# A change to a kernel

A Trainium2 kernel in raw Bass. Each change is traced through the code before it is run; then its result is given, and at the end why.

## The inputs

From the reference program:

~~~python
D_MODEL = 1024
BATCH = 1
SEQ = 2048
DEPTH = 1
CHUNK = 64
D_MIX = D_MODEL
HEAD_DIM = 64
D_ATTN = D_MIX // 2
N_Q_HEADS = D_ATTN // HEAD_DIM
N_KV_HEADS = 2
Q_PER_KV = N_Q_HEADS // N_KV_HEADS
WINDOW = 128
WINDOW_CHUNKS = WINDOW // CHUNK
ROPE_THETA = 500000.0
ROPE_DIM = HEAD_DIM // 4
D_CONV = D_MIX - D_ATTN
CONV_WIDTH = 31
D_FF = 2816
FFN_CONV_WIDTH = 3
LN_EPS = 1e-5
ALPHA = (2.0 * DEPTH) ** 0.25
BETA = (8.0 * DEPTH) ** -0.25
Q_END = N_Q_HEADS * HEAD_DIM
K_END = Q_END + N_KV_HEADS * HEAD_DIM
V_END = K_END + N_KV_HEADS * HEAD_DIM
D_IN = V_END + 2 * D_CONV
MAX_POS_OFFSET = 100000
kernel_name = "hymba_conformer_swa_sink_convffn_deepnorm"
_drawn_inputs = setup_inputs
def setup_inputs(seed: int = 0) -> dict:
    key = jax.random.key(seed)
    ks = jax.random.split(key, 20)
    f32 = jnp.float32
    L = DEPTH
    def nrm(k, shape, scale):
        return jax.random.normal(k, shape, f32) * scale
    x = jax.random.normal(ks[0], (BATCH, SEQ, D_MODEL), f32)
    offsets = jax.random.randint(ks[1], (BATCH, 1), 0, MAX_POS_OFFSET, dtype=jnp.int32)
    positions = offsets + jnp.arange(SEQ, dtype=jnp.int32)[None, :]
    in_ln_g = 1.0 + nrm(ks[2], (D_MODEL,), 0.02)
    in_ln_b = nrm(ks[3], (D_MODEL,), 0.02)
    col_scale = jnp.concatenate([jnp.ones((K_END,), f32),
                                 jnp.full((V_END - K_END,), BETA, f32),
                                 jnp.ones((D_IN - V_END,), f32)])
    w_in = nrm(ks[4], (L, D_MODEL, D_IN), D_MODEL ** -0.5) * col_scale
    sinks = nrm(ks[5], (L, N_Q_HEADS), 0.5)
    conv_w = nrm(ks[6], (L, CONV_WIDTH, D_CONV), CONV_WIDTH ** -0.5)
    conv_b = nrm(ks[7], (L, D_CONV), 0.02)
    conv_ln_g = 1.0 + nrm(ks[8], (L, D_CONV), 0.02)
    conv_ln_b = nrm(ks[9], (L, D_CONV), 0.02)
    w_o = nrm(ks[10], (L, D_MIX, D_MODEL), BETA * D_MIX ** -0.5)
    ln1_g = 1.0 + nrm(ks[11], (L, D_MODEL), 0.02)
    ln1_b = nrm(ks[12], (L, D_MODEL), 0.02)
    w_up = nrm(ks[13], (L, D_MODEL, 2 * D_FF), D_MODEL ** -0.5)
    ffn_conv_w = nrm(ks[14], (L, FFN_CONV_WIDTH, 2 * D_FF), FFN_CONV_WIDTH ** -0.5)
    ffn_conv_b = nrm(ks[15], (L, 2 * D_FF), 0.02)
    w_down = nrm(ks[16], (L, D_FF, D_MODEL), BETA * D_FF ** -0.5)
    ln2_g = 1.0 + nrm(ks[17], (L, D_MODEL), 0.02)
    ln2_b = nrm(ks[18], (L, D_MODEL), 0.02)
    return {"x": x, "positions": positions, "in_ln_g": in_ln_g, "in_ln_b": in_ln_b,
            "w_in": w_in, "sinks": sinks, "conv_w": conv_w, "conv_b": conv_b,
            "conv_ln_g": conv_ln_g, "conv_ln_b": conv_ln_b, "w_o": w_o,
            "ln1_g": ln1_g, "ln1_b": ln1_b, "w_up": w_up, "ffn_conv_w": ffn_conv_w,
            "ffn_conv_b": ffn_conv_b, "w_down": w_down, "ln2_g": ln2_g, "ln2_b": ln2_b}
def setup_inputs(seed=0):
    import zlib
    import numpy as np
    out = dict(_drawn_inputs(seed))
    spreads = {}
    factors = {'in_ln_b': 2.818,
     'sinks': 64.0,
     'conv_b': 6.649,
     'conv_ln_g': 8.0,
     'conv_ln_b': 21.428,
     'ln1_g': 2.698,
     'ln1_b': 2.759,
     'ffn_conv_b': 6.421,
     'ln2_g': 8.2,
     'ln2_b': 8.342}
    for name, (base, spread) in spreads.items():
        noise = np.random.default_rng([zlib.crc32(name.encode()), seed]).standard_normal(out[name].shape)
        drawn = base * np.exp(spread * noise) if base else spread * noise
        out[name] = __import__('jax').numpy.asarray(drawn.astype(out[name].dtype))
    for name, factor in factors.items():
        out[name] = (out[name] * factor).astype(out[name].dtype)
    return out
~~~

## The kernel

This version passes the check below. Parts that the changes do not touch are left out, as marked.

~~~python
from contextlib import ExitStack
import numpy as np
import concourse.bass as bass
from concourse import mybir
F32 = mybir.dt.float32
F32R = mybir.dt.float32r
I32 = mybir.dt.int32
ALU = mybir.AluOpType
ACT = mybir.ActivationFunctionType
AX = mybir.AxisListType
P = 128
SEQ = 2048
D = 1024
HEAD = 64
# ... lines 15 to 17 left out
DC = 512
TAPS = 31
HALO = TAPS - 1
LEAD = HALO // 2
ETAPS, OTAPS = LEAD + 1, LEAD
FOLD = SEQ // 2
REACH = LEAD + FOLD
PIECES = ((0, FOLD // 2), (FOLD // 2, FOLD // 2 + 1))
# ... lines 26 to 29 left out
ROT = HEAD // 4
ROPE_THETA = 500000.0
ALPHA = 2.0 ** 0.25
KT = D // P
NT = SEQ // P
BLK = 512
NB = SEQ // BLK
RB = BLK // P
CT = DC // P
# ... lines 39 to 48 stand in the diff
PAR_LNG = PAR_CB + CT
PAR_LNB = PAR_LNG + CT
PAR_FTAPS = PAR_LNB + CT
PAR_FB = PAR_FTAPS + 2 * FT * FTAPS
PAR_SINK = PAR_FB + 2 * FT
PAR_N = PAR_SINK + NKV * 4
CON_ID, CON_ROT, CON_ONES, CON_FREQ = 0, P, 2 * P, 3 * P
CON_N = 3 * P + 4
# ... lines 57 to 64 left out
        self.sem, self.eng, self.base, self.n = sem, eng, 0, 0
# ... lines 66 to 69 left out
    def wait(self, n=None):
# ... lines 71 to 80 left out
def phase_project(nc, x, positions, ln_g, ln_b, w_tiles, par, con, h_scr, qkv_scr, conv_scr, trig_scr):
    ctx = ExitStack()
    with ctx:
        def sb(name, shape, dt=F32):
            return ctx.enter_context(nc.sbuf_tensor(name, shape, dt))
        used = []
# ... lines 87 to 103 stand in the diff
        g_bc, b_bc = gb[:, 0:D], gb[:, D:2 * D]
        part, both = gb[:, 0:FOLD + 1], gb[:, REACH + 1:REACH + 1 + REACH]
        ident = sb("a_ident", [P, P])
        taps = sb("a_taps", [P, CT, TAPS])
        cbias = sb("a_cbias", [P, CT])
        ctaps, cbias2 = sb("a_ctaps", [P, CT, ETAPS]), sb("a_cbias2", [P, CT])
        stat = sb("a_stat", [P, RB, 2, 6])
        mv = sb("a_mv", [P, RB, 2])
        vs = sb("a_vs", [P, 5, RB])
        veps, root, inv, tmp, rstd = (vs[:, k, :] for k in range(5))
        nmr = sb("a_nmr", [P, RB])
        ang, turns, freq = sb("a_ang", [P, P]), sb("a_turns", [P, P]), sb("a_freq", [P, 4])
        trig = sb("a_trig", [P, 3, P])
        pos = sb("a_pos", [P, P], I32)
        half_pi = sb("a_half_pi", [P, 1])
        mm = [ctx.enter_context(nc.psum_tensor(f"a_mm{k}", [P, BLK], F32)) for k in range(4)]
        acc = ctx.enter_context(nc.psum_tensor("a_acc", [P, SEQ], F32))
        tp = [acc[:, k * D:(k + 1) * D].rearrange("p (k t) -> p k t", k=KT) for k in range(2)]
        con_ld, par_ld = sem("a_con_ld"), sem("a_par_ld")
# ... lines 123 to 128 stand in the diff
        whi_ok, wlo_ok = sem("a_whi"), sem("a_wlo")
        mm_ok, mm_free = sem("a_mm"), sem("a_mm_free")
        pad_ok, glu_ok = sem("a_pad"), sem("a_glu")
        conv_ok, conv_free, dve_seq = sem("a_conv"), sem("a_conv_free"), sem("a_dve")
        stats_seen, prod_ok, part_ok = sem("a_stats_seen"), sem("a_prod"), sem("a_part")
        q_st = [sem(f"a_q_st{s}") for s in range(2)]
        c_st = [sem(f"a_c_st{s}") for s in range(2)]
        pos_ld, ang_seq, ang_ok, trig_ok, trig_st = (sem("a_" + n) for n in ("pos_ld", "ang_seq", "ang", "trig", "trig_st"))
        half_pi_ok, ctaps_ok = sem("a_half_pi_ok"), sem("a_ctaps_ok")
        block = ctx.enter_context(nc.Block())
        def tap_of(j, k):
            return taps[:, bass.ds(j, 1), k:k + 1].rearrange("p o t -> p (o t)")
        def phases(slot, n):
# ... lines 142 to 147 stand in the diff
            for r in range(RB):
                sp.dma_start(xs[:, r, :], x[bass.ts(r, P), :]).then_inc(x_ld[r], 16)
            sp.dma_start(g_bc, row_to_all(ln_g)).then_inc(par_ld, 16)
# ... lines 151 to 195 stand in the diff
            def take_gate(e, k, bank):
# ... lines 197 to 239 stand in the diff
            nc.scalar.activation(trig[:, 1, :], ang[:], ACT.Sin).then_inc(trig_ok, 1)
            nc.scalar.activation(trig[:, 2, :], ang[:], ACT.Sin, scale=-1.0).then_inc(trig_ok, 1)
            act.wait_ge(trig_ok, 3)
            act.dma_start(trig_scr.rearrange("c f (t q) -> (f t) c q", t=NT), trig[:, :, :]).then_inc(trig_st, 16)
            for r in range(RB):
                act.wait_ge(h_st[r], 16 * NB)
            act.sem_inc(conv_free, 32)
            def tap_products(j, at):
                for i in range(at * OTAPS * NP // 8, (at + 1) * OTAPS * NP // 8):
                    k, c = divmod(i, NP)
                    first, size = PIECES[c]
                    if i == 0:
                        act.wait_ge(glu_ok, NB * j + (NB + 1))
                        act.wait_ge(conv_ok, j + 1)
                    if k:
                        act.wait_ge(part_ok, (OTAPS - 1) * NP * j + (i - NP + 1))
# ... lines 256 to 283 stand in the diff
                            act.wait_ge(conv_ok, j)
                        take_a(NB * i + n, j % 2, n, n)
                        tap_products(j - 1, n)
                    elif kind == "gate":
                        take_gate(NB * i + n, NB * j + n, n)
                        tap_products(j - 1, NB + n)
# ... lines 290 to 299 stand in the diff
            act.wait_ge(trig_st, 16)
        @block.gpsimd
# ... lines 302 to 340 stand in the diff
                    k, c = divmod(i, NP)
                    first, size = PIECES[c]
                    if k == 0:
                        continue
                    pool.wait_ge(prod_ok, OTAPS * NP * j + (i + 1))
                    if k > 1:
# ... lines 347 to 363 stand in the diff
            STEPS = 2 * RB + RB + 4
            def stats(n, r):
                chain.base, chain.n = n * STEPS, 2 * r
                dve.wait_ge(x_ld[r], n * 16 + 16)
                for a in range(2):
                    chain.inc(nc.vector.bn_stats(stat[:, r, a, :], xs[:, r, a * BLK:(a + 1) * BLK]))
            def block_stats(n):
                chain.wait()
                dve.sem_inc(stats_seen, 1)
                for r in range(RB):
                    chain.inc(nc.vector.bn_aggr(mv[:, r, :], stat[:, r, :, :].rearrange("p a s -> p (a s)")))
                chain.wait()
                nc.vector.tensor_scalar(veps, mv[:, :, 1], EPS, None, ALU.add).then_inc(veps_ok, 1)
                dve.wait_ge(root_ok, n + 1)
                chain.inc(nc.vector.reciprocal(inv, root))
                dve.wait_ge(veps_ok, n + 1)
                refine_rstd(nc, chain, rstd, veps, inv, tmp)
                chain.wait()
                nc.vector.scalar_tensor_tensor(out=nmr[:], in0=mv[:, :, 0], scalar=-1.0, in1=rstd, op0=ALU.mult,
                                               op1=ALU.mult).then_inc(nmr_ok, 1)
# ... lines 384 to 421 stand in the diff
            seq.wait()
            seq.inc(nc.vector.tensor_scalar(ang[:], ang[:], freq[:, 0:1], None, ALU.mult))
            seq.wait()
            seq.inc(nc.vector.tensor_scalar(turns[:], ang[:], 1 / TWO_PI, ROUND, ALU.mult, ALU.add))
            seq.wait()
            seq.inc(nc.vector.tensor_scalar(turns[:], turns[:], ROUND, None, ALU.subtract))
# ... lines 428 to 440 left out
            with dve.Fori(0, CT) as j:
# ... lines 442 to 447 left out
                dve.wait_ge(glu_ok, NB * j + (NB + 1))
# ... lines 449 to 454 left out
                for k in range(1, ETAPS):
# ... lines 456 to 459 left out
                    chain.inc(nc.vector.scalar_tensor_tensor(out=mixed, in0=both[:, k:k + FOLD], scalar=flat(ctaps[:, bass.ds(j, 1), k:k + 1]),
                                                             in1=mixed, op0=ALU.mult, op1=ALU.add))
                to = conv_out[:, bass.ds(j % 2, 1), :].rearrange("p o (m f) -> p f (o m)", f=2)
# ... lines 463 to 467 left out
                chain.inc(nc.vector.tensor_tensor(to[:, 1, :], mixed, part[:, 1:], ALU.subtract))
                chain.wait()
                assert chain.n == OPS
                nc.vector.tensor_tensor(to[:, 1, :], to[:, 1, :], even, ALU.subtract).then_inc(conv_ok, 1)
# ... lines 472 to 515 stand in the diff
        nc.gpsimd.sem_clear(range(nums[0], nums[-1] + 1))
class Tile:
    def __init__(self, i, k):
        self.t, self.slot, self.nth = 2 * i + k, k % 2, i + k // 2
    def tokens(self):
        return bass.ts(self.t, P) if isinstance(self.t, int) else bass.ds(self.t * P, P)
def after(eng, sem, value):
    if not isinstance(value, int) or value > 0:
# ... lines 524 to 535 left out
P1, P5, P6, P4, P7, P2, P3 = range(7)
SPAN = SEQ // 2
HK = KT // 2
# ... lines 539 to 541 left out
BANK = {Q1: 0, Q2: 0, Q6: 1, Q7: 2, Q4: 2, Q5: 3, Q3: 3}
POS = {Q1: 0, Q7: 1, Q6: 2, Q5: 3, Q2: 4, Q4: 5, Q3: 6}
# ... lines 544 to 558 left out
def phase_rest(nc, trig_scr, par, con, w_o, ln1_g, ln1_b, h_scr, qkv_scr, conv_scr, h1T_scr, w_tiles, act_scr, w_down, ln_g, ln_b, h1_scr, out):
    ctx, mix, up = ExitStack(), ExitStack(), ExitStack()
    with ctx:
        def sb(name, shape, dt=F32, home=up):
            return home.enter_context(nc.sbuf_tensor(name, shape, dt))
        def ps(name, shape, home=up):
            return home.enter_context(nc.psum_tensor(name, shape, F32))
        def sem(name):
            return ctx.enter_context(nc.semaphore(name))
        def msb(name, shape, dt=F32):
            return mix.enter_context(nc.sbuf_tensor(name, shape, dt))
        def mps(name, shape):
            return mix.enter_context(nc.psum_tensor(name, shape, F32))
# ... lines 572 to 595 left out
        ident, ones = msb("m_ident", [P, P]), msb("m_ones", [P, P])
# ... lines 597 to 629 left out
        centre_ok, square_ok, cy_ok, cn_ok, gate_ok, gate_exp_ok, swish_ok = (sem("m_" + n) for n in ("centre", "square", "cy", "cn", "gate", "gate_exp", "swish"))
        conv_hi_ok, conv_lo_ok, attn_hi_ok, attn_lo_ok = (sem("m_" + n) for n in ("conv_hi", "conv_lo", "attn_hi", "attn_lo"))
        vw_ok, shift_ok, exp_ok, inv_ok, prob_ok, probT_ok = (sem("m_" + n) for n in ("vw", "shift", "exp", "inv", "prob", "probT"))
        resid_ok, mlv_ok, ly_ok, norm_ok, scaled_ok, h1_ok, h1T_ok = (sem("m_" + n) for n in ("resid", "mlv", "mly", "norm", "scaled", "h1", "h1T"))
# ... lines 634 to 636 left out
        PAD = FTAPS - 1
# ... lines 638 to 640 left out
        w_raw = sb("u_w_raw", [P, 2, KT, P])
        w_sum = sb("u_w_sum", [P, 3, HK, P])
        u2 = sb("u_u2", [P, BLK])
        w_hi = sb("u_w_hi", [P, 7, HK, P], F32R)
        w_lo = sb("u_w_lo", [P, 7, HK, P], F32R)
# ... lines 646 to 650 left out
        bias = sb("u_bias", [P, 2 * FT])
        mm = [ps(f"u_mm{b}", [P, BLK]) for b in range(4)]
        y = ps("u_y", [P, 2, SPAN])
        g, odd = gy[:, 0, :], gy[:, 1, :]
        early = z[:, :, PAD:].rearrange("p m (k t) -> p m k t", k=HK // 2)
        spare = gy[:, :, :].rearrange("p m t -> p (m t)").rearrange("p (k t) -> p k t", k=HK)
        w_ld = sem("u_w_ld")
        b11_ld, b12_ld, b22_ld, b21_ld = (sem("u_" + n) for n in ("b11_ld", "b12_ld", "b22_ld", "b21_ld"))
        diff_ok, t4_ok = sem("u_diff"), sem("u_t4")
        rhi_ok, rlo_ok, sum_ok, whi_ok, wlo_ok = (sem("u_" + n) for n in ("rhi", "rlo", "sum", "whi", "wlo"))
        mm_ok = sem("u_mm")
# ... lines 662 to 669 left out
        PAIRS = NT // 2
# ... lines 671 to 676 left out
        h1 = sb("d_h1", [P, 2, BLK], F32, ctx)
# ... lines 678 to 680 left out
        g_bc, b_bc = sb("d_g", [P, D], F32, ctx), sb("d_b", [P, D], F32, ctx)
# ... lines 682 to 689 left out
        h1_ld, row_ld, out_st = sem("d_h1_ld"), sem("d_row_ld"), sem("d_out_st")
# ... lines 691 to 693 left out
        left_ok, right_ok = sem("d_left"), sem("d_right")
        dc21_ok, dc22_ok, dc11_ok, dc12_ok = sem("d_c21"), sem("d_c22"), sem("d_c11"), sem("d_c12")
        ln_seq, dsum_ok, mean_ok, ssq_ok, lv_ok, ls_ok, gain_ok, out_ok = (sem("d_" + n) for n in ("ln_seq", "sum", "mean", "ssq", "lv", "ls", "gain", "out"))
        block = ctx.enter_context(nc.Block())
        LO, HI = 0, 1
        FIRST, SECOND = slice(0, BLK), slice(BLK, D)
# ... lines 700 to 702 left out
        def tile_of(half, i):
            return 2 * (i // RB) * RB + half * RB + i % RB
        PIECES = {P1: [(0, 0)], P5: [(0, 1)], P6: [(1, 1)], P4: [(1, 0)], P7: [(1, 1), (0, 1)], P2: [(1, 0)], P3: [(1, 1)]}
        FIRST_PIECE = [HALF * (ph + (ph > P7)) for ph in range(7)]
        def piece(ph, k, which=0):
# ... lines 708 to 710 left out
        LN_ORDER = [(HI, i) for i in range(PAIRS)] + [(LO, i) for i in range(PAIRS)]
# ... lines 712 to 806 left out
        def bodies(eng, body, last=1):
            def at(t):
                return Tile(t // 2, t % 2) if 0 <= t < NT else None
# ... lines 810 to 911 left out
            def at(t):
                return Tile(t // 2, t % 2) if 0 <= t < NT else None
# ... lines 914 to 1145 left out
            def weights_hi(st, s):
                if not st.opens():
                    act.wait_ge(mm_ok, made(st.plus(-1), s))
                if s in (Q5, Q6, Q7, Q3):
                    act.wait_ge(sum_ok, 4 * st.i + {Q5: 1, Q6: 2, Q7: 3, Q3: 4}[s])
                else:
                    act.wait_ge(w_ld, 16 * st.i + 16)
                nc.scalar.copy(w_hi[:, s, :, :], left_of(s)).then_inc(whi_ok, 1)
# ... lines 1154 to 1426 left out
        def _(dve):
            def weights_lo(st, s):
                dve.wait_ge(whi_ok, split(st, s))
                nc.vector.tensor_tensor(w_lo[:, s, :, :], left_of(s), w_hi[:, s, :, :].bitcast(F32), ALU.subtract).then_inc(wlo_ok, 1)
# ... lines 1431 to 1746 left out
            nc.vector.tensor_tensor(spare, spare, stage[:, 2, :, :], ALU.subtract).then_inc(t4_ok, 1)
# ... lines 1748 to 1774 left out
        def _(pe):
            def product(st, s, fresh):
                pe.wait_ge(wlo_ok, split(st, s))
                if fresh is not None:
                    pe.wait_ge(rlo_ok, 7 * fresh + FORMS[fresh].index(s) + 1)
                if s in FRESH:
                    after(pe, {Q1: c11_ok, Q6: u2_ok, Q7: c21_ok, Q5: c12_ok}[s], st.i)
                else:
                    pe.wait_ge({Q2: p1_ok, Q4: u3_ok, Q3: c22_ok}[s], st.i + 1)
                for k in range(HK):
                    for w, part in ((w_hi, HI_PART), (w_hi, LO_PART), (w_lo, HI_PART)):
                        last = nc.tensor.matmul(mm[BANK[s]][:], w[:, s, k, :], forms[:, POS[s], part, k, :],
                                                start=(s in FRESH and k == 0 and w is w_hi and part == HI_PART),
                                                stop=(k == HK - 1 and w is w_lo), skip_group_check=s not in FRESH)
                last.then_inc(mm_ok, 1)
# ... lines 1790 to 1814 left out
            def turn_values(n):
                pe.wait_ge(vc_ld[n.slot], n.nth * 32 + 32)
# ... lines 1817 to 1850 left out
            def turn_rows(q):
                pe.wait_ge(h1_ok, q.t + 1)
                pe.wait_ge(conv_lo_ok, q.t + 3 if not isinstance(q.t, int) else min(q.t + 3, NT))
# ... lines 1854 to 1911 left out
            product(opening, Q4, 0)
            product(opening, Q3, 0)
            step(Step(0, 1, 0))
            with pe.Fori(1, HALF - 1) as n:
# ... lines 1916 to 1920 left out
            with pe.Fori(HALF, FT - 1) as n:
                step(Step(n, 1, 1))
                step(Step(n, 2, 1))
# ... lines 1924 to 1934 stand in the diff
                    load_rows(sp, u + 2)
# ... lines 1936 to 1945 stand in the diff
            half, i = LN_ORDER[NT - 1]
            sp.wait_ge(out_ok, NT + 1)
            sp.dma_start(out[0, rows(half, i), SECOND], total[:, half, i, SECOND]).then_inc(out_st, 16)
        @block.gpsimd
        def _(pool):
            for ph in (P5, P6, P4, P7):
# ... lines 1952 to 1954 left out
        @block.scalar
        def _(act):
            def take(u):
                ph, i = divmod(u, PAIRS)
                if ph == P1:
# ... lines 1960 to 1965 left out
                    nc.scalar.copy(total[:, LO, i, FIRST], dy[u % BANKS][:]).then_inc(dp1_ok, 1)
                if ph == P5:
                    act.wait_ge(y_ok, u + 1)
                    nc.scalar.copy(total[:, HI, i, SECOND], dy[u % BANKS][:]).then_inc(p5_ok, 1)
            def row_of(n):
                half, i = LN_ORDER[n]
                return total[:, half, i, :]
            def row_sums(n):
                half, i = LN_ORDER[n]
                act.wait_ge(right_ok if half == HI else dc12_ok, i + 1)
# ... lines 1976 to 1981 left out
                nc.scalar.activation(unused[:], row_of(n), ACT.Identity, accum_out=row_sum[:]).then_inc(dsum_ok, 1)
            def row_squares(n):
# ... lines 1984 to 1987 left out
                nc.scalar.activation(unused[:], row_of(n), ACT.Square, bias=minus_mean[:], accum_out=squares_sum[:]).then_inc(ssq_ok, 1)
            def root(n):
                act.wait_ge(lv_ok, n + 1)
                nc.scalar.activation(ls[:], lv[:], ACT.Sqrt).then_inc(ls_ok, 1)
            def store(n):
# ... lines 1993 to 1998 stand in the diff
                n = norm_at(u)
                if 0 < u < UNITS - 1:
# ... lines 2001 to 2006 stand in the diff
                if ph < P3 and i:
                    for k in SHARE[i - 1]:
                        piece_hi(act, ph + 1, k)
# ... lines 2010 to 2016 left out
            half, i = LN_ORDER[NT - 1]
            act.wait_ge(out_ok, NT)
            act.dma_start(out[0, rows(half, i), FIRST], total[:, half, i, FIRST]).then_inc(out_st, 16)
            act.wait_ge(out_st, 16 * NT + 16)
        @block.vector
        def _(dve):
            def take(u):
# ... lines 2024 to 2036 left out
                elif ph == P4:
# ... lines 2038 to 2040 left out
                    dve.wait_ge(h1_ld, 32 * (i + 1))
                    nc.vector.scalar_tensor_tensor(out=total[:, :, i, FIRST], in0=h1[:], scalar=ALPHA, in1=total[:, :, i, FIRST],
                                                   op0=ALU.mult, op1=ALU.add).then_inc(left_ok, 1)
                elif ph == P7:
                    dve.wait_ge(left_ok, i + 1)
# ... lines 2046 to 2048 left out
                    dve.wait_ge(h1_ld, 32 * (PAIRS + i + 1))
                    nc.vector.scalar_tensor_tensor(out=total[:, :, i, SECOND], in0=h1[:], scalar=ALPHA, in1=total[:, :, i, SECOND],
                                                   op0=ALU.mult, op1=ALU.add).then_inc(right_ok, 1)
                elif ph == P2:
                    nc.vector.tensor_tensor(q11, q11, ps, ALU.add).then_inc(dc11_ok, 1)
                else:
                    dve.wait_ge(right_ok, i + 1)
                    nc.vector.tensor_tensor(q12, q12, ps, ALU.add).then_inc(dc12_ok, 1)
            def row_mean(n):
# ... lines 2058 to 2060 left out
                nc.vector.tensor_scalar(minus_mean[:], row_sum[:], -1.0 / D, None, ALU.mult).then_inc(mean_ok, 1)
            def row_rstd(n):
# ... lines 2063 to 2065 left out
                nc.vector.tensor_scalar(lv[:], squares_sum[:], 1.0 / D, EPS, ALU.mult, ALU.add).then_inc(lv_ok, 1)
# ... lines 2067 to 2071 left out
            def row_gain(n):
                half, i = LN_ORDER[n]
                r = total[:, half, i, :]
                nc.vector.scalar_tensor_tensor(out=r, in0=r, scalar=minus_mean[:], in1=g_bc[:], op0=ALU.add, op1=ALU.mult).then_inc(gain_ok, 1)
            def row_out(n):
                half, i = LN_ORDER[n]
                r = total[:, half, i, :]
                dve.wait_ge(gain_ok, n + 1)
                nc.vector.scalar_tensor_tensor(out=r, in0=r, scalar=lr[:, n % 2:n % 2 + 1], in1=b_bc[:], op0=ALU.mult, op1=ALU.add).then_inc(out_ok, 1)
# ... lines 2081 to 2100 left out
            def last_row():
                row = total[:, LO, PAIRS - 1, :]
# ... lines 2103 to 2106 left out
                dve.wait_ge(dc11_ok, PAIRS)
                seq.inc(nc.vector.bn_stats(last_stat[:, 0, :], row[:, FIRST]))
                take(UNITS - 1)
                dve.wait_ge(dc12_ok, PAIRS)
                seq.inc(nc.vector.bn_stats(last_stat[:, 1, :], row[:, SECOND]))
                seq.wait()
                dve.sem_inc(stats_seen, 1)
# ... lines 2114 to 2120 left out
                for at in halves:
                    nc.vector.scalar_tensor_tensor(out=row[:, at], in0=row[:, at], scalar=last_mv[:, 0:1], in1=g_bc[:, at],
                                                   op0=ALU.subtract, op1=ALU.mult).then_inc(gain_ok, 1)
# ... lines 2124 to 2130 left out
        def _(pe):
            def bank_free(u):
                ph, i = divmod(u, PAIRS)
                done = {P1: dp1_ok, P5: p5_ok, P6: du2_ok, P4: p4_ok, P7: dc22_ok, P2: dc11_ok, P3: dc12_ok}[ph]
                pe.wait_ge(done, i + 1)
# ... lines 2136 to 2150 left out
def build(nc, io, out):
    def scratch(name, shape):
        return nc.dram_tensor(name, shape, F32, kind="Internal").ap()
    h, h1 = scratch("h_scr", (NT, P, D)), scratch("h1_scr", (NT, P, D))
    qkv, conv = scratch("qkv_scr", (QT, P, SEQ)), scratch("conv_scr", (CT, P, SEQ))
# ... lines 2156 to 2160 left out
def lay_out(v):
# ... lines 2162 to 2177 left out
    con = np.zeros((P, CON_N), np.float32)
# ... lines 2179 to 2203 left out
~~~

## The check

Each version is built for the chip and then run in the instruction-level simulator with its race detector on. The run must end, and the outputs must be finite and agree with the reference within bounds. A version can fail by a data race, a semaphore race, a deadlock, NaN or inf, wrong values, a read of memory that it has not written, or a refusal by the build. The simulator fills memory that was never written with NaN and refuses most reads of bytes that still belong to an earlier tile.

## Change 1, to the kernel above

~~~diff
--- before.py
+++ after.py
@@ -39,10 +39,9 @@
 QT = QKV // P
 FT = DFF // P
 HALF = FT // 2
-STREAM = [("a", 0), ("gate", 0)]
-for _j in range(1, CT):
-    STREAM += [("a", _j), ("gate", _j), ("qkv", _j - 1)]
-STREAM += [("qkv", _j) for _j in range(CT - 1, QT)]
+STREAM = [("a", 0), ("gate", 0), ("qkv", 0), ("a", 1), ("gate", 1), ("qkv", 1), ("a", 2), ("gate", 2), ("a", 3), ("gate", 3)]
+STREAM += [("qkv", _j) for _j in range(2, QT)]
+OPEN = 3
 IN_TILES = [{"a": QT, "gate": QT + CT, "qkv": 0}[_kind] + _j for _kind, _j in STREAM]
 PAR_TAPS = 0
 PAR_CB = PAR_TAPS + CT * TAPS
@@ -87,17 +86,24 @@
         def sem(name):
             used.append(ctx.enter_context(nc.semaphore(name)))
             return used[-1]
-        hT_hi = sb("a_hT_hi", [P, KT, SEQ], F32R)
-        hT_lo = sb("a_hT_lo", [P, KT, SEQ], F32R)
+        with ExitStack() as early:
+            early.enter_context(nc.sbuf_tensor("a_first_blocks", [P, NB - 1, KT, BLK], F32))
+            h_rows = early.enter_context(nc.sbuf_tensor("a_h_rows", [P, RB, D], F32))
+        hT_hi = sb("a_hT_hi", [P, NB, KT, BLK], F32R)
+        hT_lo = sb("a_hT_lo", [P, NB, KT, BLK], F32R)
         w_raw = sb("a_w_raw", [P, 2, KT, P])
         w_hi = sb("a_w_hi", [P, 2, KT, P], F32R)
         w_lo = sb("a_w_lo", [P, 2, KT, P], F32R)
+        with ExitStack() as early:
+            early.enter_context(nc.sbuf_tensor("a_glu_first", [P, 2, REACH + 1], F32))
+            w3_hi = early.enter_context(nc.sbuf_tensor("a_w3_hi", [P, KT, P], F32R))
+            w3_lo = early.enter_context(nc.sbuf_tensor("a_w3_lo", [P, KT, P], F32R))
         glu = sb("a_glu", [P, 2, 2, REACH + 1])
         sig = sb("a_sig", [P, 2, BLK // 2])
         q_out = sb("a_q_out", [P, 2, BLK])
         spare = sb("a_spare", [P, D + 2])
         xs = sb("a_xs", [P, RB, D])
-        hs = [glu[:, 1, 0, 0:D], glu[:, 1, 1, 0:D], q_out[:, :, :].rearrange("p s t -> p (s t)"), spare[:, 0:D]]
+        w3_raw = q_out[:, :, :].rearrange("p s t -> p (s t)").rearrange("p (k c) -> p k c", k=KT)
         prod = spare[:, :].rearrange("p (s t) -> p s t", s=2)
         conv_out = xs[:, :, :].rearrange("p (s a) d -> p s (a d)", s=2)
         gb = sb("a_gb", [P, 2 * (REACH + 1)])
@@ -123,6 +129,7 @@
         x_ld = [sem(f"a_x_ld{r}") for r in range(RB)]
         h_st = [sem(f"a_h_st{r}") for r in range(RB)]
         w_ld = [sem(f"a_w_ld{s}") for s in range(2)]
+        w3_ld = sem("a_w3_ld")
         veps_ok, root_ok, nmr_ok = sem("a_veps"), sem("a_root"), sem("a_nmr")
         norm_ok, scaled_ok, h_ok = sem("a_norm"), sem("a_scaled"), sem("a_h")
         tp_ok, tp_free, hi_ok, lo_ok = sem("a_tp"), sem("a_tp_free"), sem("a_hi"), sem("a_lo")
@@ -142,6 +149,21 @@
             return glu[:, slot, :, bass.ds(n * (BLK // 2) + LEAD, BLK // 2)]
         def by_phase(bank):
             return mm[bank][:].rearrange("p (m f) -> p f m", f=2)
+        CONV_DONE = [("qkv", 1), ("gate", 2), ("qkv", 2), ("qkv", 4)]
+        def row(n, r):
+            return xs[:, r, :] if n == NB - 1 else h_rows[:, r, :]
+        def at(n, r):
+            return n, slice(None), slice(r * P, (r + 1) * P)
+        def list_raw(i):
+            return w3_raw if i == OPEN - 1 else w_raw[:, i if i < OPEN else (i - OPEN) % 2, :, :]
+        def list_hi(i):
+            return w3_hi[:, :, :] if i == OPEN - 1 else w_hi[:, i if i < OPEN else (i - OPEN) % 2, :, :]
+        def list_lo(i):
+            return w3_lo[:, :, :] if i == OPEN - 1 else w_lo[:, i if i < OPEN else (i - OPEN) % 2, :, :]
+        def list_landed(i):
+            if i == OPEN - 1:
+                return w3_ld, 16
+            return (w_ld[i], 16) if i < OPEN else (w_ld[(i - OPEN) % 2], 16 * ((i - OPEN) // 2 + 2))
         @block.sync
         def _(sp):
             sp.dma_start(ident[:], con[:, CON_ID:CON_ID + P]).then_inc(con_ld, 16)
@@ -151,45 +173,54 @@
             sp.dma_start(b_bc, row_to_all(ln_b)).then_inc(par_ld, 16)
             sp.dma_start(taps[:], par[:, PAR_TAPS:PAR_TAPS + CT * TAPS].rearrange("p (c t) -> p c t", c=CT)).then_inc(par_ld, 16)
             sp.dma_start(cbias[:], par[:, PAR_CB:PAR_CB + CT]).then_inc(par_ld, 16)
-            for s in range(2):
-                sp.dma_start(w_raw[:, s, :, :], w_tiles[s, :, :, :]).then_inc(w_ld[s], 16)
+            def load_list(i):
+                sp.dma_start(list_raw(i), w_tiles[i, :, :, :]).then_inc(list_landed(i)[0], 16)
             def reload(n, r):
                 sp.wait_ge(norm_ok, RB * n + (r + 1))
-                sp.dma_start(xs[:, r, :], x[bass.ds((n * RB + (RB + r)) * P, P), :]).then_inc(x_ld[r], 16)
+                t = RB * (n + 1) + r
+                sp.dma_start(xs[:, r, :], x[t * P:(t + 1) * P, :]).then_inc(x_ld[r], 16)
             def store(n, r):
                 sp.wait_ge(h_ok, RB * n + (r + 1))
-                sp.dma_start(h_scr[bass.ds(RB * n + r, 1), :, :].rearrange("o p d -> p (o d)"), hs[r]).then_inc(h_st[r], 16)
-            with sp.Fori(0, NB - 1) as n:
+                sp.dma_start(h_scr[RB * n + r, :, :], row(n, r)).then_inc(h_st[r], 16)
+            for i in range(OPEN):
+                load_list(i)
+            for n in range(NB - 1):
                 reload(n, 0)
                 for r in range(1, RB):
                     reload(n, r)
                     store(n, r - 1)
                 store(n, RB - 1)
+            for i in range(OPEN, OPEN + 2):
+                sp.wait_ge(wlo_ok, i - OPEN + 1)
+                load_list(i)
             for r in range(RB):
                 store(NB - 1, r)
-            with sp.Fori(0, CT - 1) as j:
-                for u in range(4):
-                    sp.wait_ge(wlo_ok, 4 * j + (u + 1))
-                    sp.dma_start(w_raw[:, u % 2, :, :], w_tiles[bass.ds(4 * j + (u + 2), 1), :, :, :].rearrange("o p k c -> p (o k) c")).then_inc(w_ld[u % 2], 16)
+            for i in range(OPEN + 2, len(STREAM)):
+                sp.wait_ge(wlo_ok, i - 1)
+                load_list(i)
             for r in range(RB):
                 sp.wait_ge(h_st[r], 16 * NB)
         @block.scalar
         def _(act):
-            def weights_hi(nth, slot):
-                act.wait_ge(w_ld[slot], nth * 16)
-                nc.scalar.copy(w_hi[:, slot, :, :], w_raw[:, slot, :, :]).then_inc(whi_ok, 1)
+            def weights_hi(i):
+                act.wait_ge(*list_landed(i))
+                nc.scalar.copy(list_hi(i), list_raw(i)).then_inc(whi_ok, 1)
             def block_root(n):
                 act.wait_ge(veps_ok, n + 1)
                 nc.scalar.activation(root, veps, ACT.Sqrt).then_inc(root_ok, 1)
             def norm(n, r):
                 act.wait_ge(nmr_ok, n + 1)
-                if not (isinstance(n, int) and n == 0):
-                    act.wait_ge(h_st[r], n * 16)
-                nc.scalar.activation(hs[r], xs[:, r, :], ACT.Identity, bias=nmr[:, r:r + 1],
+                if 0 < n < NB - 1:
+                    act.wait_ge(h_st[r], 16 * n)
+                nc.scalar.activation(row(n, r), xs[:, r, :], ACT.Identity, bias=nmr[:, r:r + 1],
                                      scale=rstd[:, r:r + 1]).then_inc(norm_ok, 1)
             def hi_of(n, r):
                 act.wait_ge(tp_ok, RB * n + (r + 1))
-                nc.scalar.copy(hT_hi[:, :, bass.ds((RB * n + r) * P, P)], tp[r % 2]).then_inc(hi_ok, 1)
+                if n == NB - 1 and r == 0:
+                    for s in range(RB):
+                        act.wait_ge(h_st[s], 16 * (NB - 1))
+                b, k, t = at(n, r)
+                nc.scalar.copy(hT_hi[:, b, k, t], tp[r % 2]).then_inc(hi_ok, 1)
             def take_a(e, slot, n, bank):
                 act.wait_ge(mm_ok, e + 1)
                 nc.scalar.copy(phases(slot, n), by_phase(bank)).then_inc(mm_free, 1)
@@ -197,43 +228,59 @@
                 act.wait_ge(mm_ok, e + 1)
                 act.wait_ge(glu_ok, k + 1)
                 nc.scalar.activation(sig[:, :, :], by_phase(bank), ACT.Sigmoid).then_inc(mm_free, 1)
+            def store_q(e, k):
+                act.wait_ge(mm_free, e + 1)
+                act.dma_start(qkv_scr[k // NB, :, bass.ts(k % NB, BLK)], q_out[:, k % 2, :]).then_inc(q_st[k % 2], 16)
+            def take_q(e, k, bank):
+                act.wait_ge(mm_ok, e + 1)
+                act.wait_ge(q_st[k % 2], 16 * (k // 2 + 1))
+                nc.scalar.copy(q_out[:, k % 2, :], mm[bank][:]).then_inc(mm_free, 1)
             nc.scalar.preload_act_table(ACT.Sqrt)
-            act.sem_inc(mm_free, 2)
             act.sem_inc(conv_ok, 1)
             act.sem_inc(q_st[0], 16)
             act.sem_inc(q_st[1], 16)
             block_root(0)
             for r in range(RB):
                 norm(0, r)
-            weights_hi(1, 0)
-            weights_hi(1, 1)
-            def block(n, first, last):
+            weights_hi(0)
+            hi_of(0, 0)
+            weights_hi(1)
+            hi_of(0, 1)
+            weights_hi(2)
+            hi_of(0, 2)
+            hi_of(0, 3)
+            block_root(1)
+            for r in range(RB):
+                norm(1, r)
+            for n in range(1, NB):
+                last, e = n == NB - 1, OPEN * (n - 1)
+                if n == 1:
+                    take_a(e, 0, n - 1, 1)
                 hi_of(n, 0)
+                if n > 1:
+                    take_a(e, 0, n - 1, 1)
                 hi_of(n, 1)
-                if not first:
-                    take_a(2 * n - 2, 0, n - 1, 2)
                 if not last:
                     block_root(n + 1)
                 hi_of(n, 2)
-                if not last:
-                    norm(n + 1, 0)
+                take_gate(e + 1, n - 1, 2)
                 hi_of(n, 3)
                 if not last:
-                    for r in range(1, RB):
+                    for r in range(RB):
                         norm(n + 1, r)
-                if not first:
-                    take_gate(2 * n - 1, n - 1, 3)
-            block(0, True, False)
-            for f in range(ROT // 2):
-                act.dma_start(pos[f * NT:(f + 1) * NT, :], positions.rearrange("o (t q) -> (o t) q", t=NT)).then_inc(pos_ld, 16)
-            act.dma_start(freq[:], con[:, CON_FREQ:CON_FREQ + 4]).then_inc(pos_ld, 16)
-            with act.Fori(1, NB - 1) as n:
-                block(n, False, False)
-            block(NB - 1, False, True)
-            take_a(2 * NB - 2, 0, NB - 1, 2)
-            weights_hi(2, 0)
-            take_gate(2 * NB - 1, NB - 1, 3)
-            weights_hi(2, 1)
+                take_q(e + 2, n - 1, 3)
+                store_q(e + 2, n - 1)
+                if n == 1:
+                    for f in range(ROT // 2):
+                        act.dma_start(pos[f * NT:(f + 1) * NT, :], positions.rearrange("o (t q) -> (o t) q", t=NT)).then_inc(pos_ld, 16)
+                    act.dma_start(freq[:], con[:, CON_FREQ:CON_FREQ + 4]).then_inc(pos_ld, 16)
+            e = OPEN * (NB - 1)
+            take_a(e, 0, NB - 1, 1)
+            weights_hi(3)
+            take_gate(e + 1, NB - 1, 2)
+            weights_hi(4)
+            take_q(e + 2, NB - 1, 3)
+            store_q(e + 2, NB - 1)
             act.wait_ge(half_pi_ok, 1)
             act.wait_ge(ang_ok, 2)
             nc.scalar.activation(trig[:, 0, :], turns[:], ACT.Sin, bias=half_pi[:], scale=-1.0).then_inc(trig_ok, 1)
@@ -256,28 +303,20 @@
                     dst = prod[:, i % 2, 0:size] if k else part[:, first:first + size]
                     src = glu[:, j % 2, 1, first + k:first + k + size]
                     nc.scalar.activation(dst, src, ACT.Copy, scale=tap_of(j, 2 * k + 1)).then_inc(prod_ok, 1)
-            def store_q(e, k):
-                act.wait_ge(mm_free, e + 3)
-                act.dma_start(qkv_scr[k // NB, :, bass.ts(k % NB, BLK)], q_out[:, k % 2, :]).then_inc(q_st[k % 2], 16)
             def take_qkv(i, j):
                 for n in range(NB):
                     e, k = NB * i + n, NB * j + n
-                    act.wait_ge(mm_ok, e + 1)
-                    act.wait_ge(q_st[k % 2], 16 * (k // 2 + 1))
-                    nc.scalar.copy(q_out[:, k % 2, :], mm[n][:]).then_inc(mm_free, 1)
+                    take_q(e, k, n)
                     if n:
                         store_q(e - 1, k - 1)
-                    if j >= CT - 1:
-                        last_tap_products(NB * (j - CT + 1) + n)
+                    if 2 <= j < 4:
+                        tap_products(CT - 1, NB * (j - 2) + n)
                 store_q(e, k)
             def store_conv(j):
                 act.wait_ge(conv_ok, j + 2)
                 act.wait_ge(conv_free, 16 * (j + 2))
                 act.dma_start(conv_scr[j, :, :], conv_out[:, j % 2, :]).then_inc(conv_free, 16)
-            def last_tap_products(at):
-                if at < 2 * NB:
-                    tap_products(CT - 1, at)
-            for i, (kind, j) in enumerate(STREAM[2:], 2):
+            for i, (kind, j) in enumerate(STREAM[OPEN:], OPEN):
                 for n in range(NB):
                     if kind == "a":
                         if n == 0:
@@ -290,10 +329,9 @@
                 if kind == "qkv":
                     take_qkv(i, j)
                 if i + 2 < len(STREAM):
-                    weights_hi(i // 2 + 2, i % 2)
-                if kind == "qkv" and j < CT - 1:
-                    store_conv(j)
-            store_conv(CT - 1)
+                    weights_hi(i + 2)
+                if (kind, j) in CONV_DONE:
+                    store_conv(CONV_DONE.index((kind, j)))
             act.wait_ge(conv_free, 16 * (CT + 2))
             for s in range(2):
                 act.wait_ge(q_st[s], 16 * (QT * NB // 2 + 1))
@@ -302,39 +340,35 @@
         def _(pool):
             nc.gpsimd.memset(half_pi[:], float(np.pi / 2)).then_inc(half_pi_ok, 1)
             nc.gpsimd.memset(glu[:, 0, :, 0:LEAD], 0.0).then_inc(glu_ok, 1)
-            def weights_lo(s, slot):
-                pool.wait_ge(whi_ok, s + 1)
-                nc.gpsimd.tensor_tensor(w_lo[:, slot, :, :], w_raw[:, slot, :, :], w_hi[:, slot, :, :].bitcast(F32),
-                                        ALU.subtract).then_inc(wlo_ok, 1)
+            def weights_lo(i):
+                pool.wait_ge(whi_ok, i + 1)
+                nc.gpsimd.tensor_tensor(list_lo(i), list_raw(i), list_hi(i).bitcast(F32), ALU.subtract).then_inc(wlo_ok, 1)
             def add_bias(n, r):
                 pool.wait_ge(scaled_ok, RB * n + (r + 1))
-                nc.gpsimd.tensor_tensor(hs[r], hs[r], b_bc, ALU.add).then_inc(h_ok, 1)
+                nc.gpsimd.tensor_tensor(row(n, r), row(n, r), b_bc, ALU.add).then_inc(h_ok, 1)
             def gate(e, slot, n):
-                pool.wait_ge(mm_free, e + 3)
+                pool.wait_ge(mm_free, e + 1)
                 v = phases(slot, n)
                 nc.gpsimd.tensor_tensor(v, v, sig[:, :, :], ALU.mult).then_inc(glu_ok, 1)
             pool.sem_inc(part_ok, 2)
             pool.wait_ge(par_ld, 64)
             for r in range(RB):
                 add_bias(0, r)
-            weights_lo(0, 0)
-            weights_lo(1, 1)
+            for i in range(OPEN):
+                weights_lo(i)
             add_bias(1, 0)
             add_bias(1, 1)
-            with pool.Fori(1, NB - 1) as n:
+            for n in range(1, NB):
                 add_bias(n, 2)
                 add_bias(n, 3)
-                add_bias(n + 1, 0)
-                add_bias(n + 1, 1)
-                gate(2 * n - 1, 0, n - 1)
-            add_bias(NB - 1, 2)
-            add_bias(NB - 1, 3)
-            gate(2 * NB - 3, 0, NB - 2)
-            weights_lo(2, 0)
-            gate(2 * NB - 1, 0, NB - 1)
-            weights_lo(3, 1)
-            pool.wait_ge(h_st[0], 16 * NB)
-            pool.wait_ge(tp_ok, NT)
+                if n < NB - 1:
+                    add_bias(n + 1, 0)
+                    add_bias(n + 1, 1)
+                gate(OPEN * (n - 1) + 1, 0, n - 1)
+            weights_lo(3)
+            gate(OPEN * (NB - 1) + 1, 0, NB - 1)
+            weights_lo(4)
+            pool.wait_ge(mm_ok, OPEN * NB)
             nc.gpsimd.memset(glu[:, 1, :, 0:LEAD], 0.0).then_inc(pad_ok, 1)
             def tap_sums(j, at):
                 for i in range(at * OTAPS * NP // 8, (at + 1) * OTAPS * NP // 8):
@@ -347,17 +381,17 @@
                         pool.wait_ge(part_ok, (OTAPS - 1) * NP * j + (i - 2 * NP + 3))
                     p = part[:, first:first + size]
                     nc.gpsimd.tensor_tensor(p, p, prod[:, i % 2, 0:size], ALU.add).then_inc(part_ok, 1)
-            for i, (kind, j) in enumerate(STREAM[2:], 2):
+            for i, (kind, j) in enumerate(STREAM[OPEN:], OPEN):
                 for n in range(NB):
                     if kind == "a":
                         tap_sums(j - 1, n)
                     elif kind == "gate":
                         gate(NB * i + n, j % 2, n)
                         tap_sums(j - 1, NB + n)
-                    elif 0 <= j - (CT - 1) < 2:
-                        tap_sums(CT - 1, NB * (j - (CT - 1)) + n)
+                    elif 2 <= j < 4:
+                        tap_sums(CT - 1, NB * (j - 2) + n)
                 if i + 2 < len(STREAM):
-                    weights_lo(i + 2, i % 2)
+                    weights_lo(i + 2)
         @block.vector
         def _(dve):
             chain = Count(dve_seq, dve)
@@ -384,38 +418,41 @@
                 assert chain.n == STEPS
             def scale(n, r):
                 dve.wait_ge(norm_ok, RB * n + (r + 1))
-                nc.vector.tensor_tensor(hs[r], hs[r], g_bc, ALU.mult).then_inc(scaled_ok, 1)
+                nc.vector.tensor_tensor(row(n, r), row(n, r), g_bc, ALU.mult).then_inc(scaled_ok, 1)
             def lo_of(n, r):
                 dve.wait_ge(hi_ok, RB * n + (r + 1))
-                at = bass.ds((RB * n + r) * P, P)
-                nc.vector.tensor_tensor(hT_lo[:, :, at], tp[r % 2], hT_hi[:, :, at].bitcast(F32), ALU.subtract).then_inc(lo_ok, 1)
-            def block(n, last):
-                scale(n, 2)
-                scale(n, 3)
-                lo_of(n, 0)
-                if last:
-                    for r in range(1, RB):
-                        lo_of(n, r)
-                    return
-                stats(n + 1, 0)
-                stats(n + 1, 1)
-                lo_of(n, 1)
-                stats(n + 1, 2)
-                stats(n + 1, 3)
-                block_stats(n + 1)
-                lo_of(n, 2)
-                scale(n + 1, 0)
-                lo_of(n, 3)
-                scale(n + 1, 1)
+                b, k, t = at(n, r)
+                nc.vector.tensor_tensor(hT_lo[:, b, k, t], tp[r % 2], hT_hi[:, b, k, t].bitcast(F32), ALU.subtract).then_inc(lo_ok, 1)
             for r in range(RB):
                 stats(0, r)
             block_stats(0)
             dve.wait_ge(par_ld, 64)
-            scale(0, 0)
-            scale(0, 1)
-            with dve.Fori(0, NB - 1) as n:
-                block(n, False)
-            block(NB - 1, True)
+            for r in range(RB):
+                scale(0, r)
+            for r in range(RB):
+                lo_of(0, r)
+                stats(1, r)
+            block_stats(1)
+            scale(1, 0)
+            scale(1, 1)
+            for n in range(1, NB):
+                scale(n, 2)
+                scale(n, 3)
+                lo_of(n, 0)
+                if n < NB - 1:
+                    stats(n + 1, 0)
+                    stats(n + 1, 1)
+                lo_of(n, 1)
+                if n < NB - 1:
+                    stats(n + 1, 2)
+                    stats(n + 1, 3)
+                    block_stats(n + 1)
+                lo_of(n, 2)
+                if n < NB - 1:
+                    scale(n + 1, 0)
+                lo_of(n, 3)
+                if n < NB - 1:
+                    scale(n + 1, 1)
             seq = Count(ang_seq, dve)
             dve.wait_ge(pos_ld, 16 * (ROT // 2 + 1))
             seq.inc(nc.vector.tensor_copy(ang[:], pos[:]))
@@ -472,44 +509,55 @@
         @block.tensor
         def _(pe):
             def transposes(n, r):
-                pe.wait_ge(h_ok, RB * n + (r + 1))
+                t = RB * n + r
+                pe.wait_ge(h_ok, t + 1)
+                if t >= 2:
+                    pe.wait_ge(lo_ok, t - 1)
                 for k in range(KT):
-                    last = nc.tensor.transpose(tp[r % 2][:, k, :], hs[r][:, bass.ts(k, P)], ident[:])
+                    last = nc.tensor.transpose(tp[r % 2][:, k, :], row(n, r)[:, bass.ts(k, P)], ident[:])
                 last.then_inc(tp_ok, 1)
-            def products(slot, ks, rhs_at, bank, done):
-                for k in ks:
-                    for w, h in ((w_hi, hT_hi), (w_hi, hT_lo), (w_lo, hT_hi)):
-                        last = nc.tensor.matmul(mm[bank][:], w[:, slot, k, :], h[:, k, rhs_at],
-                                                start=(k == 0 and w is w_hi and h is hT_hi),
-                                                stop=(k == KT - 1 and w is w_lo))
-                if done:
-                    last.then_inc(mm_ok, 1)
-            def sweep(n, m, half):
-                if half == 0:
-                    pe.wait_ge(mm_free, 2 * n + (m + 1))
-                products(m, range(half * KT // 2, (half + 1) * KT // 2), bass.ds(n * BLK, BLK), 2 + m, half == 1)
+            def product(hi, lo, n, k, bank):
+                for w, h in ((hi, hT_hi), (hi, hT_lo), (lo, hT_hi)):
+                    last = nc.tensor.matmul(mm[bank][:], w[:, k, :], h[:, n, k, :], start=(k == 0 and w is hi and h is hT_hi),
+                                            stop=(k == KT - 1 and w is lo))
+                return last
+            def sweeps(n, first, last):
+                for at in range(first, last):
+                    i, k = divmod(at, KT)
+                    if at == 0:
+                        pe.wait_ge(lo_ok, RB * (n + 1))
+                    if k == 0:
+                        if n == 0:
+                            pe.wait_ge(wlo_ok, i + 1)
+                        else:
+                            pe.wait_ge(mm_free, OPEN * (n - 1) + i + 1)
+                    m = product(list_hi(i), list_lo(i), n, k, 1 + i)
+                    if k == KT - 1:
+                        m.then_inc(mm_ok, 1)
+            ALL = OPEN * KT
+            AHEAD = {1: (10, 15, 18, 21), 2: (6, 12, 18, 21), 3: (6, 12, 18, 21)}
             pe.wait_ge(con_ld, 16)
             for r in range(RB):
-                if r >= 2:
-                    pe.wait_ge(lo_ok, r - 1)
                 transposes(0, r)
-            pe.wait_ge(wlo_ok, 2)
-            with pe.Fori(1, NB) as n:
-                pe.wait_ge(lo_ok, RB * n)
+            for n in range(1, NB):
+                done = 0
                 for r in range(RB):
-                    pe.wait_ge(lo_ok, RB * n + (r - 1))
+                    sweeps(n - 1, done, AHEAD[n][r])
                     transposes(n, r)
-                    sweep(n - 1, r // 2, r % 2)
-            pe.wait_ge(lo_ok, NT)
-            for m in range(2):
-                for half in range(2):
-                    sweep(NB - 1, m, half)
-            with pe.Fori(0, CT - 1) as j:
-                for u in range(4):
-                    pe.wait_ge(wlo_ok, 4 * j + (u + 3))
-                    for n in range(NB):
-                        pe.wait_ge(mm_free, 4 * NB * j + (2 * NB + NB * u + n - 1))
-                        products(u % 2, range(KT), bass.ts(n, BLK), n, True)
+                    done = AHEAD[n][r]
+                sweeps(n - 1, done, ALL)
+            sweeps(NB - 1, 0, ALL)
+            def lists(i, slot):
+                pe.wait_ge(wlo_ok, i + 1)
+                for n in range(NB):
+                    pe.wait_ge(mm_free, NB * i + (n - 3))
+                    for k in range(KT):
+                        m = product(w_hi[:, slot, :, :], w_lo[:, slot, :, :], n, k, n)
+                    m.then_inc(mm_ok, 1)
+            with pe.Fori(0, (len(STREAM) - OPEN) // 2) as q:
+                lists(2 * q + OPEN, 0)
+                lists(2 * q + (OPEN + 1), 1)
+            lists(len(STREAM) - 1, 0)
         ctx.pop_all().close()
         nums = sorted(s.num for s in used)
         assert nums == list(range(nums[0], nums[-1] + 1))
@@ -1924,11 +1972,6 @@
             step(Step(FT - 1, 1, 1))
         @block.sync
         def _(sp):
-            def load_h1(i, cols, free):
-                if free is not None:
-                    sp.wait_ge(*free)
-                for half in (LO, HI):
-                    sp.dma_start(h1[:, half, :], h1_scr[tile_of(half, i), :, cols]).then_inc(h1_ld, 16)
             for u in range(UNITS):
                 ph, i = divmod(u, PAIRS)
                 if 1 < u and u + 2 < UNITS:
@@ -1936,10 +1979,6 @@
                 if 1 < u and ph < P3:
                     for k in SHARE[i]:
                         load_piece(sp, ph + 1, k)
-                if ph == P4:
-                    load_h1(i, FIRST, (left_ok, i) if i else None)
-                if ph == P7:
-                    load_h1(i, SECOND, (right_ok, i) if i else (left_ok, PAIRS))
                 if u == PAIRS * P7:
                     sp.dma_start(g_bc[:], row_to_all(ln_g)).then_inc(row_ld, 16)
                     sp.dma_start(b_bc[:], row_to_all(ln_b)).then_inc(row_ld, 16)
@@ -1993,6 +2032,11 @@
                 half, i = LN_ORDER[n]
                 act.wait_ge(out_ok, n + 1)
                 act.dma_start(out[0, rows(half, i), :], total[:, half, i, :]).then_inc(out_st, 16)
+            def load_h1(i, cols, free):
+                if free is not None:
+                    act.wait_ge(*free)
+                for half in (LO, HI):
+                    act.dma_start(h1[:, half, :], h1_scr[tile_of(half, i), :, cols]).then_inc(h1_ld, 16)
             nc.scalar.preload_act_table(ACT.Sqrt)
             for u in range(UNITS):
                 ph, i = divmod(u, PAIRS)
@@ -2001,6 +2045,10 @@
                     rows_hi(act, u + 1)
                 if u:
                     take(u - 1)
+                if ph == P4:
+                    load_h1(i, FIRST, (left_ok, i) if i else None)
+                if ph == P7:
+                    load_h1(i, SECOND, (right_ok, i) if i else (left_ok, PAIRS))
                 if n is not None:
                     row_sums(n)
                     row_squares(n)
~~~

### Trace

1. Hunks in the diff's order.
- `STREAM`, `OPEN = 3`: tile order, which sets `IN_TILES` and `w_tiles`.
- Buffers: `h_rows` placed under the end of `hT_hi`; `w3_hi`/`w3_lo` under `glu` slot 1; `w3_raw` over `q_out`; `hs` gone; semaphore `w3_ld` added.
- Helpers `row`, `at`, `list_*`, `CONV_DONE`.
- SP: loads, reloads and stores unrolled (`x_ld`, `w_ld`, `h_st`).
- ACT: `norm`, `hi_of`, opening with `take_q`; the initial `mm_free` increment of 2 removed; stream from index 3.
- Pool: `weights_lo`, `add_bias`, `gate`, pad memset behind `mm_ok`.
- DVE: `scale`, `lo_of`, block loop.
- PE: `sweeps` over banks 1 to 3, `AHEAD`, `lists`.
- Last phase: `load_h1` moves from SP to ACT.

2. Stream counts. QT = 768/128 = 6 and CT = 4, so the old length is 2 + 9 + 3 = 14 and the new one is 10 + 4 = 14. PE runs `Fori(0, 5)` over lists 3 to 12, then list 13 in slot 0; (13 − 3) % 2 = 0 agrees.

3. Do the overlays fit? `a_first_blocks` is 3·8·512·4 = 49152 bytes and `h_rows` 16384, together the 65536 of `hT_hi`; `h_rows` is exactly block 3. `a_glu_first` is 2·1040·4 = 8320 bytes; with the two w3 tensors at 4096 each it reaches 16512, below `glu`'s 16640. `w3_raw` holds 8·128 = 1024 words, the size of `q_out`. The total hardly moves.

4. w3 lifetime. `take_q(2, 0, 3)` overwrites `q_out` after `mm_ok` 3. PE raised that after `wlo_ok` 3, so ACT and Pool had finished with `w3_raw`. Slot 1 of `glu` is first touched by Pool after `pool.wait_ge(mm_ok, OPEN * NB)` = 12, and by `take_a(12, 1, 0, 0)` after `mm_ok` 13. All w3 matmuls are finished by then.

5. Bank counts without the initial 2. Sweeps: list i of block n waits `mm_free` 3(n−1)+i+1, exactly the take of that bank's earlier contents. List 3: n=1 waits 12+1−3 = 10, the take of e = 9 in bank 1; n=2 waits 11, n=3 waits 12. List 4, n=0 waits 13, the take of e = 12 in bank 0. Pool's `gate` waits e+1, the matching `take_gate`. These agree.

6. Weight slots. `weights_hi(3)` overwrites slot 0 after `take_a(9…)`, which waits `mm_ok` 10; `weights_hi(4)` follows `mm_ok` 11. SP loads 3 and 4 wait `wlo_ok` 1 and 2, load 5 waits 4. Landed values: list 3 needs `w_ld[0]` 32, list 5 needs 48. Each load starts only after the previous one in its slot was consumed, so `w_ld` is unambiguous.

7. Can the opening deadlock? PE does 10 steps of block 0 before `transposes(1, 0)`, needing `wlo_ok` 2; Pool gives three of these before `add_bias(1, 0)`, and ACT's `weights_hi(1)` needs only `hi_of(0, 0)`. ACT's `take_a(0…)` needs `mm_ok` 1 at PE step 8, before tp_ok 5. At n=2, `take_a(3…)` follows `hi_of(2, 0)`; PE reaches step 12 before `transposes(2, 1)`. `take_gate(4…)` needs `glu_ok` 2, from Pool after `add_bias(2, 1)`, fed by norms issued in ACT's n=1 trip. No cycle appears.

8. `tp` reuse: `pe.wait_ge(lo_ok, t - 1)` for t ≥ 2 means tile t−2 has been split; `lo_of` itself waits `hi_ok`, so the two readers and the writer are ordered.

9. `h_rows` reuse. `norm(1, r)` and `norm(2, r)` wait `h_st[r]` at 16 and 32; PE's reads are covered by the earlier `hi_of(n-1, 3)`. For n = 3 the condition `if 0 < n < NB - 1:` skips the wait, as the row now stays in `xs`.

10. Does that skipped wait matter to `h_st`? Formerly `norm` waited `h_st[r]` at 16n for every n > 0, so a row's store had landed before the next store on that semaphore could start. Now `store(3, r)` waits only `h_ok` 13+r. That follows from `norm(3, r)`, `scale`, `add_bias`; none waits `h_st` at 48. On SP, between `store(2, r)` and `store(3, r)` stand only reloads, the `wlo_ok` 1 and 2 waits and two loads. So both stores can be in flight on `h_st[r]`.

11. Is there a wait between their counts? Yes: `hi_of(3, 0)` runs `act.wait_ge(h_st[s], 16 * (NB - 1))` = 48 for each s. It follows `tp_ok` 13, hence `h_ok` 13, which is also what lets SP issue `store(3, 0)`. With `h_st[0]` at 32, `store(2, 0)` may have added 10 and `store(3, 0)` 6: the count is 48 while row bytes remain unread. The Trainium skill's DMA page says that two DMAs in flight sharing a semaphore can meet such a threshold early, and that completion is not FIFO per issuing engine. Sharing the SP queue does not repair it.

12. What follows the wait is ACT's write to `hT_hi` block 3, the bytes `store(2, r)` reads. The ambiguous wait is the only guard for that overwrite: PE's reads are covered by `tp_ok`, SP's are not. The later `act.wait_ge(h_st[r], 16 * NB)` is the full total of 64 and is not ambiguous, but comes too late.

13. Does the reload chain order it? `stats(3, 3)` waits `x_ld[3]` from `reload(2, 3)`, queued after `store(2, 1)`; `x_ld` counts only its own load, so it says nothing of `store(2, r)` landing. Rows 2 and 3 are stored after that reload in any case.

14. Remaining places. `norm(3, r)` in place follows `nmr_ok` 4, after the statistics read `xs`. `conv_out` over `xs` follows `h_st` 64 and `tp_ok` 16. `store_conv(0)` at ("qkv", 1) needs `conv_ok` 2, whose products ran at indices 3 and 4; the other three also come after their products. Its `conv_free` wait keeps one store in flight, the guard `h_st` lost.

15. `load_h1` on ACT waits `left_ok` i after `take(u - 1)`, and the P7 start waits `left_ok` 8; DVE supplies these from earlier units. The order against the `h1_scr` stores is in lines left out.

16. Weighing: banks, weights, overlays and the opening close on their counts. The one fault is `h_st`: the wait at 48 can be met partly by `store(3, s)`, with a possible overwrite of `h_rows` behind it. The semaphore ambiguity is met first. The forecast is a semaphore race; the main doubt is whether the detector treats increments of one queue as ordered.

Verdict before the run: it fails with a semaphore race (chance of passing: 36 in 100).

### Result

The version failed with a semaphore race.

~~~text
SemaphoreRace: SP (I-121) increments semaphore 108:a_h_st2 from 48 to 64 and is not ordered after Activation (I-263)'s wait for it >= 48, which can be met by SP (I-109) (incremented it to 48) and also by this update: on hardware the wait may pass after either.
~~~

## Trying a fix

Steps 10 to 12 found this. Semaphore 108 `a_h_st2` is `h_st[2]`: I-109 is `store(2, 2)`, raising it to 48; I-121 is `store(3, 2)`, raising it to 64; I-263 is ACT's wait in `hi_of(3, 0)`. All four rows share the slip, so each last store must wait for 48.

~~~diff
--- before.py
+++ after.py
@@ -182,4 +182,6 @@
             def store(n, r):
                 sp.wait_ge(h_ok, RB * n + (r + 1))
+                if n == NB - 1:
+                    sp.wait_ge(h_st[r], 16 * n)
                 sp.dma_start(h_scr[RB * n + r, :, :], row(n, r)).then_inc(h_st[r], 16)
             for i in range(OPEN):
~~~

The new SP wait places each rise from 48 to 64 after the increments that ACT's wait counts, so 48 then proves that `store(2, r)` has read `h_rows`. It depends only on stores already issued on SP and closes no cycle. No tensor or semaphore is added. The remaining risk is a hidden second fault, chiefly `load_h1` on ACT against stores to `h1_scr` in lines left out. Chance of passing: 85 in 100.

The patched version passed the check.

The run confirms that the wait on SP ends the reported race; the patched version was not run on a chip. It cures the fault and keeps the change, giving up only that two stores of one row may be in flight together. "All four rows share the slip" goes beyond the message, which names row 2. The printed order bears the slip out for rows 2 and 3 only. `reload(2, 3)` is queued on SP after `store(2, 0)` and `store(2, 1)`, and `norm(3, r)` needs its full `x_ld[3]` count through `stats(3, 3)`. The Trainium skill's DMA page says that a copy of 128 partitions runs on all 16 engines and that each engine's increment lands after its earlier writes. So those two stores have landed before `store(3, 0)` can start, and for rows 0 and 1 the added wait is only a plain safeguard. While SP waits, its later list loads wait too. "so each last store must wait for 48" is too strong: ordering that store after ACT's wait would also do. The forecast's doubt about `load_h1` was a guess at left-out lines.

## Why change 1 failed

An increment that a wait for at least a count did not count is safe when it is ordered after that wait, or after the increments that the wait counted. Before the change, `norm` waited for `h_st[r]` at 16n in block 3 as well, and that norm fed the `h_ok` count that released the next store of the row. The change drops that wait for block 3 and waits for 48 only in `hi_of(3, 0)`, so the increment of `store(3, 2)` is ordered after neither.

The result on a chip can be wrong: `hi_of(3, 0)` could overwrite rows that `store(2, r)` still reads. Not run on a chip.

The trace in hindsight. The forecast was right. Steps 10 to 12 decided it: the skipped wait, the store issued on `h_ok` alone, 48 reachable with both stores in flight, and the overwrite behind it. The sum 32 + 10 + 6 fits row 2 or 3. Step 11 is wrong to use row 0 for it, since `store(2, 0)` has landed by then. Step 13 is false where it says that `x_ld` "says nothing of `store(2, r)` landing": the full count from `reload(2, 3)` shows it for rows 0 and 1, so for those rows step 12 is also wrong to call the wait at 48 the only guard. Step 13 is right that rows 2 and 3 are stored after that reload. That the message names row 2, the first row left open, agrees with this.

Step 10 is false in "stand only reloads, the `wlo_ok` 1 and 2 waits and two loads": other stores with their `h_ok` waits also stand between, for r = 3 `store(3, 0)` to `store(3, 2)`. None waits for `h_st`, so the finding holds. Step 15 rested partly on left-out lines. The result settles the doubt in step 16: being issued on one SP queue did not by itself count as ordering the two increments. The patched version passed with the overlays and the opening unaltered, which clears them in simulation.

To carry over. When a change moves a wait on a DMA semaphore from before the work that feeds the next store to a later place, check that the next DMA on that semaphore still cannot raise it until the wait has passed or the increments it counts have landed.
